# A change to a kernel

A Trainium2 kernel in Tile. Each change is traced through the code before it is run; then its result is given, and at the end why.

## The inputs

From the reference program:

~~~python
D_MODEL = 1024
BATCH = 1
SEQ = 256
DEPTH = 1
POOL_WINDOWS = (2, 4, 8, 16)
POOL_GROUPS = len(POOL_WINDOWS)
POOL_WIDTH = D_MODEL // 2
POOL_GROUP_DIM = POOL_WIDTH // POOL_GROUPS
ATTN_HEADS = 8
HEAD_DIM = 64
ATTN_WIDTH = ATTN_HEADS * HEAD_DIM
MOBA_BLOCK = 256
MOBA_TOPK = 3
MOBA_Q_CHUNK = 64
ROPE_THETA = 500000.0
ROT_DIM = HEAD_DIM // 4
N_BRANCHES = 2
IN_PROJ_WIDTH = POOL_WIDTH + 3 * ATTN_WIDTH + N_BRANCHES * D_MODEL
PEER_HEADS = 8
PEER_NKEYS = 128
PEER_EXPERTS = PEER_NKEYS * PEER_NKEYS
PEER_QDIM = 256
PEER_HALF = PEER_QDIM // 2
PEER_TOPK = 16
PEER_TOKEN_CHUNK = 128
EPS = 1e-6
NEG = -1e30
kernel_name = "hybrid_pool_moba_peer_adaln"
_drawn_inputs = setup_inputs
def setup_inputs(seed: int = 0) -> dict:
    key = jax.random.key(seed)
    ks = jax.random.split(key, 20)
    D = D_MODEL
    nrm = lambda k, shape, s: jax.random.normal(k, shape, jnp.float32) * s
    return {
        "x": nrm(ks[0], (BATCH, SEQ, D), 1.0),
        "c": nrm(ks[1], (BATCH, D), 1.0),
        "w_ada": nrm(ks[2], (DEPTH, D, 6 * D), 0.5 * D ** -0.5),
        "b_ada": nrm(ks[3], (DEPTH, 6 * D), 0.01),
        "norm_mix_g": 1.0 + nrm(ks[4], (DEPTH, D), 0.02),
        "w_in": nrm(ks[5], (DEPTH, D, IN_PROJ_WIDTH), D ** -0.5),
        "pool_w": nrm(ks[6], (DEPTH, POOL_GROUPS, POOL_GROUP_DIM, POOL_GROUP_DIM), POOL_GROUP_DIM ** -0.5),
        "pool_scale": 1.0 + nrm(ks[7], (DEPTH, POOL_WIDTH), 0.1),
        "w_branch_pool": nrm(ks[8], (DEPTH, POOL_WIDTH, D), POOL_WIDTH ** -0.5),
        "w_branch_attn": nrm(ks[9], (DEPTH, ATTN_WIDTH, D), ATTN_WIDTH ** -0.5),
        "w_out": nrm(ks[10], (DEPTH, D, D), D ** -0.5),
        "norm_ffn_g": 1.0 + nrm(ks[11], (DEPTH, D), 0.02),
        "peer_wq": nrm(ks[12], (DEPTH, D, PEER_HEADS * PEER_QDIM), D ** -0.5),
        "peer_sub_keys": nrm(ks[13], (DEPTH, PEER_HEADS, 2, PEER_NKEYS, PEER_HALF), PEER_HALF ** -0.5),
        "peer_u": nrm(ks[14], (DEPTH, PEER_EXPERTS, D), D ** -0.5),
        "peer_v": nrm(ks[15], (DEPTH, PEER_EXPERTS, D), 0.5),
        "norm_final_g": 1.0 + nrm(ks[16], (D,), 0.02),
    }
def setup_inputs(seed=0):
    import zlib
    import numpy as np
    out = dict(_drawn_inputs(seed))
    spreads = {}
    factors = {'b_ada': 4.771,
     'norm_mix_g': 8.0,
     'pool_scale': 3.198,
     'norm_ffn_g': 25.676,
     'norm_final_g': 8.698}
    for name, (base, spread) in spreads.items():
        noise = np.random.default_rng([zlib.crc32(name.encode()), seed]).standard_normal(out[name].shape)
        drawn = base * np.exp(spread * noise) if base else spread * noise
        out[name] = __import__('jax').numpy.asarray(drawn.astype(out[name].dtype))
    for name, factor in factors.items():
        out[name] = (out[name] * factor).astype(out[name].dtype)
    return out
~~~

## The kernel

This version passes the check below.

~~~python
from contextlib import ExitStack
import concourse.bass as bass
import concourse.tile as tile
from concourse import mybir
from concourse.masks import make_identity
from concourse._compat import with_exitstack
F32 = mybir.dt.float32
F32R = mybir.dt.float32r
BF16 = mybir.dt.bfloat16
I32 = mybir.dt.int32
U32 = mybir.dt.uint32
AF = mybir.ActivationFunctionType
ALU = mybir.AluOpType
AX = mybir.AxisListType
PSUM = bass.MemoryType.PSUM
P = 128
T = 256
D = 1024
KD = D // P
H = 8
DH = 64
NK = 128
TOPK = 16
WINDOWS = (2, 4, 8, 16)
EPS = 1e-6
LOWEST = -3.4028234663852886e38
CAND = [TOPK // (a + 1) for a in range(TOPK)]
NCAND = sum(CAND)
HALF = NK // 2
IW = 4
RAW = 7
END = 2
@with_exitstack
def layer_kernel(ctx: ExitStack, tc: tile.TileContext, A):
    nc = tc.nc
    V, S, G, PE = nc.vector, nc.scalar, nc.gpsimd, nc.tensor
    hid_stack = ExitStack()
    hid = hid_stack.enter_context(tc.tile_pool(name="hid", bufs=1, side="right", reuse_waits="tile"))
    const = ctx.enter_context(tc.tile_pool(name="const", bufs=1))
    keep = ctx.enter_context(tc.tile_pool(name="keep", bufs=1))
    stream = ctx.enter_context(tc.tile_pool(name="stream", bufs=2))
    serial = [0]
    def uid(s):
        serial[0] += 1
        return f"{s}_{serial[0]}"
    def load(src):
        t = stream.tile([P, 1024], F32, tag="raw", name=uid("raw"), bufs=RAW)
        nc.sync.dma_start(t, src)
        return t
    def split(t):
        hi = stream.tile([P, 1024], F32R, tag="whi", name=uid("whi"), bufs=2)
        lo = stream.tile([P, 1024], F32R, tag="wlo", name=uid("wlo"), bufs=2)
        split_into(hi, lo, t)
        return hi, lo
    def split_into(hi, lo, t):
        S.activation(hi, t, AF.Copy)
        V.tensor_tensor(lo, t, hi.bitcast(F32), op=ALU.subtract)
    def run(*gens):
        for g in gens:
            for _ in g:
                pass
    class Side:
        def __init__(self, gen):
            self.gen, self.credit, self.done = gen, 0.0, False
        def add(self, amount):
            self.credit += amount
            while self.credit > 0 and not self.done:
                try:
                    self.credit -= next(self.gen)
                except StopIteration:
                    self.done = True
        def flush(self):
            run(self.gen)
            self.done = True
    ident = const.tile([P, P], F32, name="ident")
    make_identity(nc, ident)
    ones = const.tile([P, P], F32, name="ones")
    V.memset(ones, 1.0)
    eps = const.tile([P, 1], F32, name="eps")
    V.memset(eps, EPS)
    pre_stack = ExitStack()
    pre = pre_stack.enter_context(tc.tile_pool(name="pre", bufs=1, reuse_waits="tile"))
    def const_load(name, key, shape, pool=pre):
        t = pool.tile(shape, F32, name=name)
        nc.sync.dma_start(t, A[key])
        return t
    c_act = keep.tile([P, D], F32, name="c_act")
    nc.sync.dma_start(c_act, A["c"])
    b_col = const_load("b_col", "b_col", [P, 48], keep)
    g_mix = const_load("g_mix", "g_mix", [P, KD])
    g_ffn = const_load("g_ffn", "g_ffn", [P, KD])
    g_out = const_load("g_out", "g_out", [P, KD], keep)
    xT = keep.tile([P, KD, T], F32, name="xT")
    sig = load(A["c"])
    S.activation(sig, sig, AF.Sigmoid)
    V.tensor_tensor(c_act, sig, c_act, op=ALU.mult)
    def mod_block(w, out):
        V.scalar_tensor_tensor(w, w, 1.0, c_act, op0=ALU.mult, op1=ALU.mult, accum_out=out)
    b_scale1 = pre.tile([P, KD], F32, name="b_scale1")
    V.tensor_scalar(b_scale1, b_col[:, KD : 2 * KD], 1.0, None, op0=ALU.add)
    def rstd_of(ss, pool, name):
        v = pool.tile([P, T], F32, tag="rs", name=uid(name), bufs=4)
        V.tensor_scalar(v, ss, 1.0 / D, EPS, op0=ALU.mult, op1=ALU.add)
        r = pool.tile([P, T], F32, tag="rs", name=uid(name), bufs=4)
        S.activation(r, ss, AF.Sqrt, bias=eps, scale=1.0 / D)
        V.reciprocal(r, r)
        q = pool.tile([P, T], F32, tag="rs", name=uid(name), bufs=4)
        V.tensor_tensor(q, r, r, op=ALU.mult)
        V.tensor_tensor(q, q, v, op=ALU.mult)
        V.tensor_scalar(q, q, -0.5, 1.5, op0=ALU.mult, op1=ALU.add)
        out = pool.tile([P, T], F32, tag="rs", name=uid(name), bufs=4)
        V.tensor_tensor(out, r, q, op=ALU.mult)
        return out
    h1 = hid.tile([P, KD, 2, T], F32R, name="h1")
    mix_stack = ExitStack()
    mix = mix_stack.enter_context(tc.tile_pool(name="mix", bufs=1, reuse_waits="tile"))
    with ExitStack() as st:
        first = st.enter_context(tc.tile_pool(name="first", bufs=1, side="right", reuse_waits="tile"))
        ps_in = st.enter_context(tc.tile_pool(name="ps_in", bufs=6, space=PSUM, reuse_waits="tile"))
        ps_t = st.enter_context(tc.tile_pool(name="ps_t", bufs=2, space=PSUM, reuse_waits="tile"))
        acc_in = [[ps_in.tile([P, 512], F32, tag="in", name=f"in{cc}{tt}") for tt in range(2)] for cc in range(3)]
        xn = first.tile([P, KD, T], F32, name="xn")
        mods = first.tile([P, 2, KD], F32, name="mods")
        dots = first.tile([P, 2, KD], F32, name="dots")
        V.memset(dots, 0.0)
        vw = None
        for k in range(KD):
            for sec in range(2):
                mod_block(load(A["w_mod"][sec, k]), dots[:, sec, k : k + 1])
            if k == 0:
                sq = first.tile([P, KD, T], F32, name="sq")
                ss = ps_t.tile([P, 512], F32, tag="t", name="ss1")
                for half in range(2):
                    ks = slice(4 * half, 4 * half + 4)
                    nc.sync.dma_start(xT[:, ks, :], A["x"][half])
                    S.activation(sq[:, ks, :], xT[:, ks, :], AF.Square)
                    for kk in range(4 * half, 4 * half + 4):
                        PE.matmul(ss[:, :T], ones, sq[:, kk, :], start=(kk == 0), stop=(kk == KD - 1))
                r1 = rstd_of(ss[:, :T], first, "rs1")
                for kk in range(KD):
                    V.tensor_tensor(xn[:, kk, :], xT[:, kk, :], r1, op=ALU.mult)
            V.tensor_tensor(mods[:, 0, k : k + 1], dots[:, 0, k : k + 1], b_col[:, k : k + 1], op=ALU.add)
            V.scalar_tensor_tensor(
                mods[:, 1, k : k + 1], dots[:, 1, k : k + 1], b_scale1[:, k : k + 1], g_mix[:, k : k + 1],
                op0=ALU.add, op1=ALU.mult,
            )
            f = first.tile([P, T], F32, tag="hf", name=f"h1f{k}", bufs=2)
            V.tensor_scalar(
                f, xn[:, k, :], mods[:, 1, k : k + 1], mods[:, 0, k : k + 1], op0=ALU.mult, op1=ALU.add
            )
            split_into(h1[:, k, 0, :], h1[:, k, 1, :], f)
            qkw = split(load(A["w_qk"][k]))
            if k % 2 == 0:
                vw = split(load(A["w_v"][k // 2]))
            for cc in range(3):
                hi, lo = qkw if cc < 2 else vw
                sl = slice(cc * 512, (cc + 1) * 512) if cc < 2 else slice((k % 2) * 512, (k % 2 + 1) * 512)
                for tt in range(2):
                    tl = slice(tt * P, (tt + 1) * P)
                    o = acc_in[cc][tt]
                    PE.matmul(o, h1[:, k, 0, tl], hi[:, sl], start=(k == 0), stop=False)
                    PE.matmul(o, h1[:, k, 0, tl], lo[:, sl], start=False, stop=False)
                    PE.matmul(o, h1[:, k, 1, tl], hi[:, sl], start=False, stop=(k == KD - 1))
        rope = [const_load(f"rope{tt}", f"rope{tt}", [P, 2, 8], mix) for tt in range(2)]
        qk = [mix.tile([P, 2, H, DH], F32, name=f"qk{tt}") for tt in range(2)]
        v_sb = [mix.tile([P, 512], F32, name=f"v{tt}") for tt in range(2)]
        for cc in range(2):
            for tt in range(2):
                o = qk[tt][:, cc]
                p3 = acc_in[cc][tt].rearrange("p (h d) -> p h d", h=H)
                S.activation(o, p3, AF.Copy)
                r = mix.tile([P, 4, H, 8], F32, tag="rope", name=f"rp{cc}{tt}", bufs=2)
                x12 = mix.tile([P, H, 16], F32, tag="x12", name=f"x12{cc}{tt}", bufs=2)
                V.tensor_copy(x12, o[:, :, 0:16])
                x1, x2 = x12[:, :, 0:8], x12[:, :, 8:16]
                cos = rope[tt][:, None, 0, :].to_broadcast([P, H, 8])
                sin = rope[tt][:, None, 1, :].to_broadcast([P, H, 8])
                V.tensor_tensor(r[:, 0], x1, cos, op=ALU.mult)
                V.tensor_tensor(r[:, 1], x2, sin, op=ALU.mult)
                V.tensor_tensor(r[:, 2], x1, sin, op=ALU.mult)
                V.tensor_tensor(r[:, 3], x2, cos, op=ALU.mult)
                V.tensor_tensor(o[:, :, 0:8], r[:, 0], r[:, 1], op=ALU.subtract)
                V.tensor_tensor(o[:, :, 8:16], r[:, 2], r[:, 3], op=ALU.add)
        for tt in range(2):
            S.activation(v_sb[tt], acc_in[2][tt], AF.Copy)
    post_stack = ExitStack()
    post = post_stack.enter_context(tc.tile_pool(name="post", bufs=1, side="right", reuse_waits="tile"))
    ps_stack = ExitStack()
    psum = ps_stack.enter_context(tc.tile_pool(name="psum", bufs=8, space=PSUM, reuse_waits="tile"))
    def bank(name):
        return psum.tile([P, 512], F32, tag="p", name=uid(name))
    def product(o, hi, lo, hT, ks, off=0, n=T):
        last = len(ks) - 1
        for j, k in enumerate(ks):
            sl = slice((off + j) * P, (off + j + 1) * P)
            PE.matmul(o, hi[:, sl], hT[:, k, 0, 0:n], start=(j == 0), stop=False)
            PE.matmul(o, hi[:, sl], hT[:, k, 1, 0:n], start=False, stop=False)
            PE.matmul(o, lo[:, sl], hT[:, k, 0, 0:n], start=False, stop=(j == last))
    mod_cols = {}
    def mod_section(sec):
        out = keep.tile([P, KD], F32, name=f"col{sec}")
        V.memset(out, 0.0)
        for k in range(KD):
            mod_block(load(A["w_mod"][sec, k]), out[:, k : k + 1])
            yield 1
        V.tensor_tensor(out, out, b_col[:, sec * KD : (sec + 1) * KD], op=ALU.add)
        mod_cols[sec] = out
    def mod_sections():
        yield from mod_section(2)
        yield from mod_section(4)
        yield from mod_section(3)
    mods_side = Side(mod_sections())
    u_sb = [mix.tile([P, 512], F32, name=f"u{tt}") for tt in range(2)]
    ps_u = [bank(f"u{tt}") for tt in range(2)]
    for k2 in range(4):
        hi, lo = split(load(A["w_u"][k2]))
        for kk in range(2):
            k = 2 * k2 + kk
            sl = slice(kk * 512, (kk + 1) * 512)
            for tt in range(2):
                tl = slice(tt * P, (tt + 1) * P)
                PE.matmul(ps_u[tt], h1[:, k, 0, tl], hi[:, sl], start=(k == 0), stop=False)
                PE.matmul(ps_u[tt], h1[:, k, 0, tl], lo[:, sl], start=False, stop=False)
                PE.matmul(ps_u[tt], h1[:, k, 1, tl], hi[:, sl], start=False, stop=(k == KD - 1))
    for tt in range(2):
        S.activation(u_sb[tt], ps_u[tt], AF.Copy)
    mask = const_load("mask", "mask", [P, T], mix)
    band = [const_load(f"band{s}", f"band{s}", [P, 4, T - s * P], mix) for s in range(2)]
    pool_w = const_load("pool_w", "pool_w", [P, 4, P], mix)
    pool_scale = const_load("pool_scale", "pool_scale", [P, 4], mix)
    att = post.tile([P, 4, 2, T], F32R, name="att")
    pooled = post.tile([P, 4, 2, T], F32R, name="pooled")
    def attention():
        qkT = [mix.tile([P, 4, T], F32, name=f"qkT{s}") for s in range(2)]
        for pr in range(4):
            for s in range(2):
                ps = bank(f"qkT{s}{pr}")
                for tt in range(2):
                    PE.transpose(
                        ps[:, tt * P : (tt + 1) * P],
                        qk[tt][:, s, 2 * pr : 2 * pr + 2, :].rearrange("p h d -> p (h d)"),
                        ident,
                    )
                S.activation(qkT[s][:, pr, :], ps[:, :T], AF.Copy)
                yield 1
        prob = [mix.tile([P, H, (tt + 1) * P], F32, name=f"prob{tt}") for tt in range(2)]
        nmxs = []
        for qt in (1, 0):
            n = (qt + 1) * P
            for p2 in range(2):
                for j in range(2):
                    ps = bank(f"sc{qt}{p2}{j}")
                    rows = slice(j * DH, (j + 1) * DH)
                    for q in range(2):
                        PE.matmul(
                            ps[:, q * n : (q + 1) * n],
                            qkT[0][rows, 2 * p2 + q, qt * P : (qt + 1) * P],
                            qkT[1][rows, 2 * p2 + q, 0:n],
                            start=True,
                            stop=True,
                        )
                    V.tensor_tensor(
                        prob[qt][:, 4 * p2 + j : 4 * p2 + 4 : 2, :],
                        ps[:, 0 : 2 * n].rearrange("p (q n) -> p q n", q=2),
                        mask[:, None, T - n :].to_broadcast([P, 2, n]),
                        op=ALU.add,
                    )
                    yield 1
            mx = mix.tile([P, H], F32, tag="mx", name=f"mx{qt}", bufs=2)
            V.tensor_reduce(mx, prob[qt], axis=AX.X, op=ALU.max)
            nmx = mix.tile([P, H], F32, tag="nmx", name=f"nmx{qt}", bufs=2)
            V.tensor_scalar(nmx, mx, -(DH**-0.5), None, op0=ALU.mult)
            nmxs.append(nmx)
            yield 1
        for qt, nmx in zip((1, 0), nmxs):
            n = (qt + 1) * P
            zs = mix.tile([P, H], F32, tag="zs", name=f"zs{qt}", bufs=2)
            for h in range(H):
                S.activation(
                    prob[qt][:, h, :], prob[qt][:, h, :], AF.Exp,
                    bias=nmx[:, h : h + 1], scale=DH**-0.5, accum_out=zs[:, h : h + 1],
                )
            rz = mix.tile([P, H], F32, tag="rz", name=f"rz{qt}", bufs=2)
            V.reciprocal(rz, zs)
            V.tensor_tensor(prob[qt], prob[qt], rz[:, :, None].to_broadcast([P, H, n]), op=ALU.mult)
            yield 1
        for pr in range(4):
            po = bank(f"pv{pr}")
            for j in range(2):
                h = 2 * pr + j
                ps = bank(f"pT{h}")
                PE.transpose(ps[:, 0:P], prob[0][:, h, :], ident)
                PE.transpose(ps[:, P : 2 * P], prob[1][:, h, 0:P], ident)
                PE.transpose(ps[:, 2 * P : 3 * P], prob[1][:, h, P : 2 * P], ident)
                pT = mix.tile([P, 3 * P], F32, tag="pT", name=f"pTs{h}", bufs=2)
                S.activation(pT, ps[:, : 3 * P], AF.Copy)
                rows = slice(j * DH, (j + 1) * DH)
                cols = slice(h * DH, (h + 1) * DH)
                yield 1
                PE.matmul(po[rows, 0:T], v_sb[0][:, cols], pT[:, 0:T], start=True, stop=False)
                PE.matmul(po[rows, P:T], v_sb[1][:, cols], pT[:, T:], start=False, stop=True)
            split_into(att[:, pr, 0, :], att[:, pr, 1, :], po[:, :T])
            yield 1
    def pooling():
        for g in range(4):
            cols = slice(g * P, (g + 1) * P)
            ps = bank(f"diff{g}")
            PE.matmul(ps[:, 0:T], u_sb[0][:, cols], band[0][:, g, :], start=True, stop=False)
            PE.matmul(ps[:, P:T], u_sb[1][:, cols], band[1][:, g, :], start=False, stop=True)
            diff = mix.tile([P, T], F32, tag="diff", name=f"diffs{g}", bufs=2)
            S.activation(diff, ps[:, :T], AF.Copy)
            yield 1
            ps2 = bank(f"mix{g}")
            PE.matmul(ps2[:, 0:T], pool_w[:, g, :], diff, start=True, stop=True)
            mixed = mix.tile([P, T], F32, tag="mixed", name=f"mixed{g}", bufs=2)
            V.tensor_scalar(mixed, ps2[:, :T], pool_scale[:, g : g + 1], None, op0=ALU.mult)
            split_into(pooled[:, g, 0, :], pooled[:, g, 1, :], mixed)
            yield 1
    def mixers():
        yield from attention()
        yield from pooling()
    zero = pre.tile([P, 512], F32, name="zero")
    V.memset(zero, 0.0)
    def clear():
        for tt in range(2):
            for q in range(8):
                nc.sync.dma_start(
                    A["wt"][tt][:, 16 * q : 16 * q + 16, :].rearrange("j (a b) t -> j a (b t)", a=4),
                    zero[:, None, :].to_broadcast([P, 4, 512]),
                )
                yield 1
    clear_side = Side(clear())
    side = Side(mixers())
    gate = post.tile([P, 16, T], F32, name="gate")
    for m in range(16):
        hi, lo = split(load(A["w_gate"][m]))
        ps = bank(f"gate{m}")
        product(ps[:, :T], hi, lo, h1, range(KD))
        S.activation(gate[:, m, :], ps[:, :T], AF.Sigmoid)
        side.add(3)
        mods_side.add(1)
        clear_side.add(0.25)
    side.flush()
    mix_stack.close()
    merged = post.tile([P, KD, 2, T], F32R, name="merged")
    for m in range(KD):
        hi, lo = split(load(A["w_branch"][m]))
        parts = []
        for b, src in enumerate((pooled, att)):
            ps = bank(f"br{m}_{b}")
            product(ps[:, :T], hi, lo, src, range(4), off=4 * b)
            t = post.tile([P, T], F32, tag="br", name=f"br{m}{b}s", bufs=4)
            V.tensor_tensor(t, ps[:, :T], gate[:, 8 * b + m, :], op=ALU.mult)
            parts.append(t)
        V.tensor_tensor(parts[0], parts[0], parts[1], op=ALU.add)
        split_into(merged[:, m, 0, :], merged[:, m, 1, :], parts[0])
        mods_side.add(1)
    warm = post.tile([P, 1], F32, name="warm")
    S.activation(warm, eps, AF.Sqrt)
    ss2 = bank("ss2")
    for m in range(KD):
        hi, lo = split(load(A["w_out"][m]))
        ps = bank(f"out{m}")
        product(ps[:, :T], hi, lo, merged, range(KD))
        V.scalar_tensor_tensor(
            xT[:, m, :], ps[:, :T], mod_cols[2][:, m : m + 1], xT[:, m, :], op0=ALU.mult, op1=ALU.add
        )
        sq = post.tile([P, T], F32, tag="sq2", name=f"sq2{m}", bufs=2)
        S.activation(sq, xT[:, m, :], AF.Square)
        PE.matmul(ss2[:, :T], ones, sq, start=(m == 0), stop=(m == KD - 1))
        mods_side.add(2)
    mods_side.flush()
    h2 = h1
    gs2 = post.tile([P, KD], F32, name="gs2")
    V.scalar_tensor_tensor(gs2, mod_cols[4], 1.0, g_ffn, op0=ALU.add, op1=ALU.mult)
    r2 = rstd_of(ss2[:, :T], post, "rs2")
    for k in range(KD):
        y = post.tile([P, T], F32, tag="h2y", name=f"h2y{k}", bufs=2)
        V.tensor_tensor(y, xT[:, k, :], r2, op=ALU.mult)
        f = post.tile([P, T], F32, tag="h2f", name=f"h2f{k}", bufs=2)
        sc, bi = gs2[:, k : k + 1], mod_cols[3][:, k : k + 1]
        S.activation(f, y, AF.Identity, bias=bi, scale=sc)
        S.activation(h2[:, k, 0, :], f, AF.Copy)
        V.tensor_tensor(h2[:, k, 1, :], f, h2[:, k, 0, :].bitcast(F32), op=ALU.subtract)
    post_stack.close()
    pre_stack.close()
    big = ctx.enter_context(tc.tile_pool(name="big", bufs=1, reuse_waits="tile"))
    act = big.tile([P, NK, T], F32, name="act")
    tail = act[:, HALF:, :].rearrange("p i t -> p (i t)")
    used = [0]
    def scratch(*shape, dtype=F32):
        n = 1
        for d in shape:
            n *= d
        t = tail[:, used[0] : used[0] + n]
        used[0] += n
        assert used[0] <= (NK - HALF) * T
        if dtype != F32:
            t = t.bitcast(dtype)
        if len(shape) > 1:
            names = "abcd"[: len(shape)]
            t = t.rearrange(
                f"p ({' '.join(names)}) -> p {' '.join(names)}", **{n: d for n, d in zip(names, shape)}
            )
        return t
    pos = const.tile([P, NCAND], F32, name="pos")
    G.iota(pos, pattern=[[1, NCAND]], base=0, channel_multiplier=0, allow_small_or_imprecise_dtypes=True)
    scores = [scratch(2 * H, NK) for tt in range(2)]
    sv = [scratch(H, 2, TOPK) for tt in range(2)]
    si = [scratch(H, 2, TOPK, dtype=U32) for tt in range(2)]
    s2s = [scratch(NK) for _ in range(4)]
    sf = scratch(H, 2, TOPK)
    cand, cexp = scratch(H, NCAND), scratch(H, NCAND)
    cv, cf, ef = (scratch(H, TOPK) for _ in range(3))
    ci = scratch(H, TOPK, dtype=U32)
    c2s = [scratch(NCAND) for _ in range(2)]
    eqs = [scratch(TOPK, NCAND) for _ in range(2)]
    ei = scratch(3, P, dtype=I32)
    gz = scratch(2, H)
    def halves(tt, ms):
        s = scores[tt]
        for m in ms:
            v = sv[tt][:, m // 2, m % 2, :]
            ix = si[tt][:, m // 2, m % 2, :]
            s2 = s2s[m % 4]
            V.max(v[:, 0:8], s[:, m, :])
            V.max_index(ix[:, 0:8], v[:, 0:8], s[:, m, :])
            yield 0.4
            V.match_replace(s2, v[:, 0:8], s[:, m, :], LOWEST)
            V.max(v[:, 8:16], s2)
            V.max_index(ix[:, 8:16], v[:, 8:16], s2)
            yield 0.7
    def candidates(out, a_of, b_of, op):
        o = 0
        for a, n in enumerate(CAND):
            V.tensor_tensor(
                out[:, :, o : o + n],
                a_of[:, :, a : a + 1].to_broadcast([P, H, n]),
                b_of[:, :, 0:n],
                op=op,
            )
            o += n
            yield 0.12
    def pairs(tt):
        gw = g_w[tt].rearrange("p (h k) -> p h k", h=H)
        V.tensor_copy(sf, si[tt])
        V.tensor_scalar(sf[:, :, 0, :], sf[:, :, 0, :], float(NK), None, op0=ALU.mult)
        yield 0.5
        yield from candidates(cand, sv[tt][:, :, 0, :], sv[tt][:, :, 1, :], ALU.add)
        yield from candidates(cexp, sf[:, :, 0, :], sf[:, :, 1, :], ALU.add)
        for h in range(H):
            V.max(cv[:, h, 0:8], cand[:, h, :])
            V.max_index(ci[:, h, 0:8], cv[:, h, 0:8], cand[:, h, :])
            c2 = c2s[h % 2]
            V.match_replace(c2, cv[:, h, 0:8], cand[:, h, :], LOWEST)
            V.max(cv[:, h, 8:16], c2)
            V.max_index(ci[:, h, 8:16], cv[:, h, 8:16], c2)
            yield 0.7
        V.tensor_copy(cf, ci)
        V.tensor_tensor(gw, cv, cv[:, :, 0:1].to_broadcast([P, H, TOPK]), op=ALU.subtract)
        S.activation(gw, gw, AF.Exp)
        V.tensor_reduce(gz[:, 0], gw, axis=AX.X, op=ALU.add)
        V.reciprocal(gz[:, 1], gz[:, 0])
        V.tensor_tensor(gw, gw, gz[:, 1, :, None].to_broadcast([P, H, TOPK]), op=ALU.mult)
        yield 1.0
        for h in range(H):
            eq = eqs[h % 2]
            V.tensor_tensor(
                eq,
                cf[:, h, :, None].to_broadcast([P, TOPK, NCAND]),
                pos[:, None, :].to_broadcast([P, TOPK, NCAND]),
                op=ALU.is_equal,
            )
            yield 0.9
            V.tensor_tensor(eq, eq, cexp[:, h, None, :].to_broadcast([P, TOPK, NCAND]), op=ALU.mult)
            yield 0.9
            V.tensor_reduce(ef[:, h, :], eq, axis=AX.X, op=ALU.add)
            yield 0.9
        V.tensor_copy(ei[:, 0, :], ef.rearrange("p h k -> p (h k)"))
        V.tensor_scalar(
            ei[:, 1, :], ei[:, 0, :], NK - 1, 14, op0=ALU.bitwise_and, op1=ALU.logical_shift_left
        )
        V.tensor_scalar(
            ei[:, 2, :], ei[:, 0, :], 7, 7, op0=ALU.logical_shift_right, op1=ALU.logical_shift_left
        )
        V.tensor_tensor(ei[:, 1, :], ei[:, 1, :], ei[:, 2, :], op=ALU.bitwise_or)
        V.tensor_tensor(g_at[tt], ei[:, 1, :], token.to_broadcast([P, P]), op=ALU.bitwise_or)
        yield 0.8
        place(tt)
    g_at = [keep.tile([P, P], I32, name=f"g_at{tt}") for tt in range(2)]
    g_w = [keep.tile([P, P], F32, name=f"g_w{tt}") for tt in range(2)]
    token = keep.tile([P, 1], I32, name="token")
    G.iota(token, pattern=[[0, 1]], base=0, channel_multiplier=1)
    def place(tt):
        rows = A["wt"][tt].rearrange("j i (t o) -> (j i t) o", o=1)
        for h in range(H):
            mine = []
            for s in range(h * TOPK, (h + 1) * TOPK):
                d = G.indirect_dma_start(
                    out=rows, out_offset=bass.IndirectOffsetOnAxis(ap=g_at[tt][:, s : s + 1], axis=0),
                    in_=g_w[tt][:, s : s + 1], in_offset=None, compute_op=ALU.add,
                )
                for e in mine:
                    tc.declare_no_dep(d.ins, e.ins, reason="experts of one head differ, and so do tokens")
                mine.append(d)
    keys = [load(A["keys"][s]) for s in range(2)]
    def chain(*gens):
        for g in gens:
            yield from g
    side = Side(iter(()))
    for m4 in range(4):
        ps_s = [bank(f"s{m4}{tt}") for tt in range(2)]
        for m2 in range(2):
            ws = [split(load(A["w_q"][4 * m4 + 2 * m2 + j])) for j in range(2)]
            ps_q = [bank(f"q{m4}{m2}{j}") for j in range(2)]
            if m4 == 0 and m2 == 0:
                for k in range(KD):
                    for (hi, lo), ps in zip(ws, ps_q):
                        sl = slice(k * P, (k + 1) * P)
                        PE.matmul(ps[:, :T], hi[:, sl], h2[:, k, 0, :], start=(k == 0), stop=False)
                        PE.matmul(ps[:, :T], hi[:, sl], h2[:, k, 1, :], start=False, stop=False)
                        PE.matmul(ps[:, :T], lo[:, sl], h2[:, k, 0, :], start=False, stop=(k == KD - 1))
            for j in range(2):
                mm = 2 * m2 + j
                m = 4 * m4 + mm
                if m > 1:
                    product(ps_q[j][:, :T], *ws[j], h2, range(KD))
                qT = stream.tile([P, T], F32, tag="qT", name=f"qT{m}", bufs=2)
                S.activation(qT, ps_q[j][:, :T], AF.Copy)
                for tt in range(2):
                    PE.matmul(
                        ps_s[tt][:, mm * P : (mm + 1) * P],
                        qT[:, tt * P : (tt + 1) * P],
                        keys[m // 8][:, (m % 8) * P : (m % 8 + 1) * P],
                        start=True,
                        stop=True,
                    )
                side.add(2.0)
                clear_side.add(0.75)
        for tt in range(2):
            S.activation(
                scores[tt][:, 4 * m4 : 4 * m4 + 4, :],
                ps_s[tt].rearrange("p (m n) -> p m n", m=4),
                AF.Copy,
            )
        side = Side(chain(side.gen, halves(1, range(4 * m4, 4 * m4 + 4)), halves(0, range(4 * m4, 4 * m4 + 4))))
    side = Side(chain(side.gen, pairs(1), pairs(0), mod_section(5)))
    for i in range(NK):
        if i == HALF:
            side.flush()
        hi, lo = split(load(A["u"][i]))
        ps = bank("u")
        for k in range(KD):
            sl = slice(k * P, (k + 1) * P)
            PE.matmul(ps, hi[:, sl], h2[:, k, :, :], start=(k == 0), stop=False)
            PE.matmul(ps[:, T:], lo[:, sl], h2[:, k, 0, :], start=False, stop=(k == KD - 1))
        rest = stream.tile([P, T], F32, tag="qT", name=uid("rest"), bufs=2)
        S.activation(rest, ps[:, T:], AF.Copy)
        V.tensor_tensor(rest, ps[:, :T], rest, op=ALU.add)
        S.activation(act[:, i, :], rest, AF.Gelu)
        side.add(1.4)
    hid_stack.close()
    late = ctx.enter_context(tc.tile_pool(name="late", bufs=2, side="right", reuse_waits="tile"))
    acc = [bank(f"acc{m}") for m in range(KD)]
    warm2 = late.tile([P, 1], F32, name="warm2", bufs=1)
    S.activation(warm2, eps, AF.Sqrt)
    last = []
    def v_step(i, m, hi, lo, w):
        sl = slice(m * P, (m + 1) * P)
        PE.matmul(acc[m], hi[:, sl], w, start=(i == 0), stop=False)
        PE.matmul(acc[m][:, T:], lo[:, sl], w[:, 0, :], start=False, stop=(i == NK - 1))
    for i in range(NK):
        if i % IW == 0:
            wt = late.tile([P, 2, IW, P], F32, tag="wt", name=uid("wt"))
            for tt in range(2):
                nc.sync.dma_start(wt[:, tt], A["wt"][tt][:, i : i + IW, :])
        hi, lo = split(load(A["v"][i]))
        a2 = act[:, i, :].rearrange("p (a t) -> p a t", a=2)
        V.tensor_tensor(a2, a2, wt[:, :, i % IW, :], op=ALU.mult)
        w = late.tile([P, 2, T], F32R, tag="w", name=uid("w"))
        split_into(w[:, 0, :], w[:, 1, :], act[:, i, :])
        if i < NK - END:
            for m in range(KD):
                v_step(i, m, hi, lo, w)
        else:
            last.append((i, hi, lo, w))
    gate2 = mod_cols[5]
    for m in range(KD):
        for i, hi, lo, w in last:
            v_step(i, m, hi, lo, w)
        for o in (acc[m][:, :T], acc[m][:, T:]):
            V.scalar_tensor_tensor(
                xT[:, m, :], o, gate2[:, m : m + 1], xT[:, m, :], op0=ALU.mult, op1=ALU.add
            )
        if m == 0:
            ss3 = bank("ss3")
        sq = late.tile([P, T], F32, tag="sq3", name=uid("sq3"))
        S.activation(sq, xT[:, m, :], AF.Square)
        PE.matmul(ss3[:, :T], ones, sq, start=(m == 0), stop=(m == KD - 1))
    r3 = rstd_of(ss3[:, :T], late, "rs3")
    for m2 in range(4):
        for m in range(2 * m2, 2 * m2 + 2):
            V.scalar_tensor_tensor(xT[:, m, :], xT[:, m, :], g_out[:, m : m + 1], r3, op0=ALU.mult, op1=ALU.mult)
        nc.sync.dma_start(A["out"][m2], xT[:, 2 * m2 : 2 * m2 + 2, :])
    ps_stack.close()
def _arrays(inputs):
    import numpy as np
    f = {k: np.asarray(v) for k, v in inputs.items()}
    c = np.ascontiguousarray
    def row_tiles(w):
        n = w.shape[1] // 512
        return c(w.reshape(4, 2, P, n, 512).transpose(3, 0, 2, 1, 4).reshape(n, 4, P, 1024))
    def col_tiles(w):
        k, n = w.shape[0] // P, w.shape[1] // P
        return c(w.reshape(k, P, n, P).transpose(2, 1, 0, 3).reshape(n, P, k * P))
    def cols(v):
        return c(v.reshape(-1, P).T)
    w_in = f["w_in"][0]
    w_ada = f["w_ada"][0]
    half = 8
    inv = np.float32(500000.0) ** (-np.arange(half, dtype=np.float32) / np.float32(half))
    ang = np.arange(T, dtype=np.float32)[:, None] * inv[None, :]
    rope = np.stack([np.cos(ang), np.sin(ang)], axis=1).astype(np.float32)
    mask = np.zeros((P, T), np.float32)
    mask[:, P:][np.triu_indices(P, 1)] = -1e30
    band = np.zeros((T, 4, T), np.float32)
    for g, w in enumerate(WINDOWS):
        for t in range(T):
            lo = max(t + 1 - w, 0)
            band[lo : t + 1, g, t] = np.float32(1.0) / np.float32(t + 1 - lo)
            band[t, g, t] -= np.float32(1.0)
    arrays = {
        "x": c(f["x"][0].T.reshape(2, 4, P, T).transpose(0, 2, 1, 3)),
        "c": c(np.broadcast_to(f["c"], (P, D))),
        "b_col": cols(f["b_ada"][0]),
        "g_mix": cols(f["norm_mix_g"][0]),
        "g_ffn": cols(f["norm_ffn_g"][0]),
        "g_out": cols(f["norm_final_g"]),
        "w_mod": c(w_ada.T.reshape(6, KD, P, D)),
        "w_qk": c(w_in[:, 512:1536].reshape(KD, P, 1024)),
        "w_v": row_tiles(w_in[:, 1536:2048])[0],
        "w_u": row_tiles(w_in[:, :512])[0],
        "w_gate": col_tiles(w_in[:, 2048:]),
        "w_branch": col_tiles(np.concatenate([f["w_branch_pool"][0], f["w_branch_attn"][0]], axis=0)),
        "w_out": col_tiles(f["w_out"][0]),
        "w_q": col_tiles(f["peer_wq"][0]),
        "keys": c(f["peer_sub_keys"][0].transpose(3, 0, 1, 2).reshape(P, 2, 1024).transpose(1, 0, 2)),
        "pool_w": c(f["pool_w"][0].transpose(1, 0, 2)),
        "pool_scale": cols(f["pool_scale"][0]),
        "u": c(f["peer_u"][0].reshape(NK, NK, KD, P).transpose(0, 3, 2, 1).reshape(NK, P, D)),
        "v": c(f["peer_v"][0].reshape(NK, NK, D)),
        "rope0": c(rope[:P]),
        "rope1": c(rope[P:]),
        "mask": mask,
        "band0": c(band[:P]),
        "band1": c(band[P:, :, P:]),
    }
    return arrays
def kernel(**inputs):
    import numpy as np
    import concourse.bacc as bacc
    from concourse.bass_utils import run_bass_kernel_spmd
    nc = bacc.Bacc("TRN2", target_bir_lowering=False, num_devices=1)
    arrays, aps = {}, {}
    for name, a in _arrays(inputs).items():
        arrays[f"in_{name}"] = a
        aps[name] = nc.dram_tensor(f"in_{name}", a.shape, mybir.dt.from_np(a.dtype), kind="ExternalInput").ap()
    aps["wt"] = [nc.dram_tensor(f"wt{tt}", (NK, NK, P), F32, kind="Internal").ap() for tt in range(2)]
    aps["out"] = nc.dram_tensor("out_y", (4, P, 2, T), F32, kind="ExternalOutput").ap()
    with tile.TileContext(nc) as tc:
        layer_kernel(tc, aps)
    r = run_bass_kernel_spmd(nc, [arrays], core_ids=[0])
    y = np.asarray(r.results[0]["out_y"])
    return np.ascontiguousarray(y.transpose(0, 2, 1, 3).reshape(D, T).T).reshape(1, T, D)
~~~

## The check

Each version is built for the chip and then run in the instruction-level simulator with its race detector on. The run must end, and the outputs must be finite and agree with the reference within bounds. A version can fail by a data race, a semaphore race, a deadlock, NaN or inf, wrong values, a read of memory that it has not written, or a refusal by the build. The simulator fills memory that was never written with NaN and refuses most reads of bytes that still belong to an earlier tile. Tile gives a tile its slot at its first write; tiles of one tag take their slots in the order in which the code first writes them, while other ready work may be reordered; a deadlock over slots is found when the kernel is built.

## Change 1, to the kernel above

~~~diff
--- before.py
+++ after.py
@@ -30,6 +30,7 @@
 IW = 4
 RAW = 7
 END = 2
+HG = 2
 @with_exitstack
 def layer_kernel(ctx: ExitStack, tc: tile.TileContext, A):
     nc = tc.nc
@@ -85,15 +86,15 @@
         nc.sync.dma_start(t, A[key])
         return t
     c_act = keep.tile([P, D], F32, name="c_act")
-    nc.sync.dma_start(c_act, A["c"])
     b_col = const_load("b_col", "b_col", [P, 48], keep)
     g_mix = const_load("g_mix", "g_mix", [P, KD])
     g_ffn = const_load("g_ffn", "g_ffn", [P, KD])
     g_out = const_load("g_out", "g_out", [P, KD], keep)
     xT = keep.tile([P, KD, T], F32, name="xT")
-    sig = load(A["c"])
-    S.activation(sig, sig, AF.Sigmoid)
-    V.tensor_tensor(c_act, sig, c_act, op=ALU.mult)
+    c_in = load(A["c"])
+    sig = stream.tile([P, 1024], F32, tag="raw", name=uid("raw"), bufs=RAW)
+    S.activation(sig, c_in, AF.Sigmoid)
+    V.tensor_tensor(c_act, sig, c_in, op=ALU.mult)
     def mod_block(w, out):
         V.scalar_tensor_tensor(w, w, 1.0, c_act, op0=ALU.mult, op1=ALU.mult, accum_out=out)
     b_scale1 = pre.tile([P, KD], F32, name="b_scale1")
@@ -138,7 +139,7 @@
                         PE.matmul(ss[:, :T], ones, sq[:, kk, :], start=(kk == 0), stop=(kk == KD - 1))
                 r1 = rstd_of(ss[:, :T], first, "rs1")
                 for kk in range(KD):
-                    V.tensor_tensor(xn[:, kk, :], xT[:, kk, :], r1, op=ALU.mult)
+                    G.tensor_tensor(xn[:, kk, :], xT[:, kk, :], r1, op=ALU.mult)
             V.tensor_tensor(mods[:, 0, k : k + 1], dots[:, 0, k : k + 1], b_col[:, k : k + 1], op=ALU.add)
             V.scalar_tensor_tensor(
                 mods[:, 1, k : k + 1], dots[:, 1, k : k + 1], b_scale1[:, k : k + 1], g_mix[:, k : k + 1],
@@ -339,7 +340,7 @@
         S.activation(gate[:, m, :], ps[:, :T], AF.Sigmoid)
         side.add(3)
         mods_side.add(1)
-        clear_side.add(0.25)
+        clear_side.add(0.1)
     side.flush()
     mix_stack.close()
     merged = post.tile([P, KD, 2, T], F32R, name="merged")
@@ -430,25 +431,33 @@
             V.max(v[:, 8:16], s2)
             V.max_index(ix[:, 8:16], v[:, 8:16], s2)
             yield 0.7
-    def candidates(out, a_of, b_of, op):
-        o = 0
-        for a, n in enumerate(CAND):
+    def candidates(out, a_of, b_of):
+        o, a = 0, 0
+        while a < TOPK:
+            n, e = CAND[a], a + 1
+            while e < TOPK and CAND[e] == n:
+                e += 1
             V.tensor_tensor(
-                out[:, :, o : o + n],
-                a_of[:, :, a : a + 1].to_broadcast([P, H, n]),
-                b_of[:, :, 0:n],
-                op=op,
+                out[:, :, o : o + n * (e - a)].rearrange("p h (a b) -> p h a b", b=n),
+                a_of[:, :, a:e, None].to_broadcast([P, H, e - a, n]),
+                b_of[:, :, None, 0:n].to_broadcast([P, H, e - a, n]),
+                op=ALU.add,
             )
-            o += n
-            yield 0.12
+            o, a = o + n * (e - a), e
+            yield 0.2
     def pairs(tt):
-        gw = g_w[tt].rearrange("p (h k) -> p h k", h=H)
         V.tensor_copy(sf, si[tt])
         V.tensor_scalar(sf[:, :, 0, :], sf[:, :, 0, :], float(NK), None, op0=ALU.mult)
         yield 0.5
-        yield from candidates(cand, sv[tt][:, :, 0, :], sv[tt][:, :, 1, :], ALU.add)
-        yield from candidates(cexp, sf[:, :, 0, :], sf[:, :, 1, :], ALU.add)
-        for h in range(H):
+        yield from candidates(cand, sv[tt][:, :, 0, :], sv[tt][:, :, 1, :])
+        yield from candidates(cexp, sf[:, :, 0, :], sf[:, :, 1, :])
+        for h0 in range(0, H, HG):
+            yield from best(tt, h0)
+    def best(tt, h0):
+        hs = slice(h0, h0 + HG)
+        n = HG * TOPK
+        sl = slice(h0 * TOPK, h0 * TOPK + n)
+        for h in range(h0, h0 + HG):
             V.max(cv[:, h, 0:8], cand[:, h, :])
             V.max_index(ci[:, h, 0:8], cv[:, h, 0:8], cand[:, h, :])
             c2 = c2s[h % 2]
@@ -456,14 +465,15 @@
             V.max(cv[:, h, 8:16], c2)
             V.max_index(ci[:, h, 8:16], cv[:, h, 8:16], c2)
             yield 0.7
-        V.tensor_copy(cf, ci)
-        V.tensor_tensor(gw, cv, cv[:, :, 0:1].to_broadcast([P, H, TOPK]), op=ALU.subtract)
+        gw = g_w[tt][:, sl].rearrange("p (h k) -> p h k", h=HG)
+        V.tensor_copy(cf[:, hs], ci[:, hs])
+        V.tensor_tensor(gw, cv[:, hs], cv[:, hs, 0:1].to_broadcast([P, HG, TOPK]), op=ALU.subtract)
         S.activation(gw, gw, AF.Exp)
-        V.tensor_reduce(gz[:, 0], gw, axis=AX.X, op=ALU.add)
-        V.reciprocal(gz[:, 1], gz[:, 0])
-        V.tensor_tensor(gw, gw, gz[:, 1, :, None].to_broadcast([P, H, TOPK]), op=ALU.mult)
-        yield 1.0
-        for h in range(H):
+        V.tensor_reduce(gz[:, 0, hs], gw, axis=AX.X, op=ALU.add)
+        V.reciprocal(gz[:, 1, hs], gz[:, 0, hs])
+        V.tensor_tensor(gw, gw, gz[:, 1, hs, None].to_broadcast([P, HG, TOPK]), op=ALU.mult)
+        yield 0.7
+        for h in range(h0, h0 + HG):
             eq = eqs[h % 2]
             V.tensor_tensor(
                 eq,
@@ -476,24 +486,21 @@
             yield 0.9
             V.tensor_reduce(ef[:, h, :], eq, axis=AX.X, op=ALU.add)
             yield 0.9
-        V.tensor_copy(ei[:, 0, :], ef.rearrange("p h k -> p (h k)"))
-        V.tensor_scalar(
-            ei[:, 1, :], ei[:, 0, :], NK - 1, 14, op0=ALU.bitwise_and, op1=ALU.logical_shift_left
-        )
-        V.tensor_scalar(
-            ei[:, 2, :], ei[:, 0, :], 7, 7, op0=ALU.logical_shift_right, op1=ALU.logical_shift_left
-        )
-        V.tensor_tensor(ei[:, 1, :], ei[:, 1, :], ei[:, 2, :], op=ALU.bitwise_or)
-        V.tensor_tensor(g_at[tt], ei[:, 1, :], token.to_broadcast([P, P]), op=ALU.bitwise_or)
-        yield 0.8
-        place(tt)
+        e = ei[:, :, sl]
+        V.tensor_copy(e[:, 0], ef[:, hs].rearrange("p h k -> p (h k)"))
+        V.tensor_scalar(e[:, 1], e[:, 0], NK - 1, 14, op0=ALU.bitwise_and, op1=ALU.logical_shift_left)
+        V.tensor_scalar(e[:, 2], e[:, 0], 7, 7, op0=ALU.logical_shift_right, op1=ALU.logical_shift_left)
+        V.tensor_tensor(e[:, 1], e[:, 1], e[:, 2], op=ALU.bitwise_or)
+        V.tensor_tensor(g_at[tt][:, sl], e[:, 1], token.to_broadcast([P, n]), op=ALU.bitwise_or)
+        place(tt, h0)
+        yield 0.6
     g_at = [keep.tile([P, P], I32, name=f"g_at{tt}") for tt in range(2)]
     g_w = [keep.tile([P, P], F32, name=f"g_w{tt}") for tt in range(2)]
     token = keep.tile([P, 1], I32, name="token")
     G.iota(token, pattern=[[0, 1]], base=0, channel_multiplier=1)
-    def place(tt):
+    def place(tt, h0):
         rows = A["wt"][tt].rearrange("j i (t o) -> (j i t) o", o=1)
-        for h in range(H):
+        for h in range(h0, h0 + HG):
             mine = []
             for s in range(h * TOPK, (h + 1) * TOPK):
                 d = G.indirect_dma_start(
@@ -536,7 +543,7 @@
                         stop=True,
                     )
                 side.add(2.0)
-                clear_side.add(0.75)
+                clear_side.add(0.8)
         for tt in range(2):
             S.activation(
                 scores[tt][:, 4 * m4 : 4 * m4 + 4, :],
@@ -544,20 +551,15 @@
                 AF.Copy,
             )
         side = Side(chain(side.gen, halves(1, range(4 * m4, 4 * m4 + 4)), halves(0, range(4 * m4, 4 * m4 + 4))))
+    clear_side.flush()
     side = Side(chain(side.gen, pairs(1), pairs(0), mod_section(5)))
     for i in range(NK):
         if i == HALF:
             side.flush()
         hi, lo = split(load(A["u"][i]))
         ps = bank("u")
-        for k in range(KD):
-            sl = slice(k * P, (k + 1) * P)
-            PE.matmul(ps, hi[:, sl], h2[:, k, :, :], start=(k == 0), stop=False)
-            PE.matmul(ps[:, T:], lo[:, sl], h2[:, k, 0, :], start=False, stop=(k == KD - 1))
-        rest = stream.tile([P, T], F32, tag="qT", name=uid("rest"), bufs=2)
-        S.activation(rest, ps[:, T:], AF.Copy)
-        V.tensor_tensor(rest, ps[:, :T], rest, op=ALU.add)
-        S.activation(act[:, i, :], rest, AF.Gelu)
+        product(ps[:, :T], hi, lo, h2, range(KD))
+        S.activation(act[:, i, :], ps[:, :T], AF.Gelu)
         side.add(1.4)
     hid_stack.close()
     late = ctx.enter_context(tc.tile_pool(name="late", bufs=2, side="right", reuse_waits="tile"))
~~~

### Trace

1. The hunks in order.
 - `HG = 2` is a new constant.
 - `c` is loaded once, into a "raw" tile `c_in`. `sig` becomes a second "raw" tile and `c_act` is now written only by the Vector multiply.
 - `xn[:, kk, :]` is produced by `G.tensor_tensor` instead of `V`.
 - The clear credit in the gate loop goes from 0.25 to 0.1.
 - `candidates` joins equal-length runs of `CAND` and uses views with three free dimensions.
 - `pairs` hands groups of two heads to the new `best`, which slices `cf, ci, cv, gz, ef, ei, g_at, g_w`.
 - `place` takes `h0` and scatters two heads per call.
 - The clear credit in the query loop goes from 0.75 to 0.8, and `clear_side.flush()` follows that loop.
 - The `u` loop uses `product` on `ps[:, :T]` and applies Gelu straight from PSUM. The `rest` tile goes.

2. The `c` hunk. `c_in = load(A["c"])` writes all 1024 columns by DMA. `S.activation(sig, c_in, AF.Sigmoid)` writes `sig`, and `V.tensor_tensor(c_act, sig, c_in, op=ALU.mult)` writes `c_act`. Is `c_act` read before it exists? Its readers are the `mod_block` calls, which come later in the code. Slots: `c_in` is first of 7, `sig` second, and the `w_mod` loads follow. `sig` depends only on `c_in`, and neither waits on a later raw tile, so no slot cycle exists. The value is c·sigmoid(c), as before.

3. `G.tensor_tensor(xn[:, kk, :], xT[:, kk, :], r1, op=ALU.mult)`. Can GpSimd reach all three operands? The Trainium skill's PSUM page bars GpSimd from PSUM. `xn` is in `first`, `xT` in `keep`, and `r1` is the `out` tile of `rstd_of`, in `first` with tag "rs"; all are SBUF. `ss`, which is PSUM, is read only by `V.tensor_scalar` and `S.activation` inside `rstd_of`. The "rs" tag has 4 slots and this call takes exactly 4, with no later user in `first`, so `r1` is not displaced. The eight instructions write disjoint slices and read nothing another of them wrote, so the read-after-write hazard between Q7 cores does not arise. The reader `V.tensor_scalar(f, xn[:, k, :], ...)` is a tracked cross-engine dependency. Closed.

4. Clear counts. `add` takes a step whenever credit is above 0. In the gate loop: m=0 gives 0.1, one step, credit −0.9. Nine further additions bring credit to about 0, so step 2 falls at m=9 or m=10 depending on rounding. At the end the credit is about −0.4, from 1.6 in and 2 out. The query loop adds 16 × 0.8 = 12.8, for a total of 14.4 and therefore 15 steps. The generator has 16. The flush runs the sixteenth; without it the last strip, `wt[1][:, 112:128, :]`, would stay unwritten. The flush stands before `side = Side(chain(..., pairs(1), ...))`, so every `place` follows every clear in code order, and the DRAM accesses to `A["wt"]` are ordered as write then accumulate.

5. `zero` lives in `pre`, and `pre_stack.close()` precedes the query loop. Do late clears read bytes that `act` has taken? `pre` holds three 32-byte tiles ahead of `zero`, so `zero` falls near the start of the pool, and if `big` begins there `act[:, 0]` to `act[:, 2]` cover it. Those rows are first written by Gelu in the `u` loop, after the flush in code order. The earlier writes into `act` are the scratch views, all in `tail = act[:, HALF:, :]`, 64 KiB further on.

6. The slot of `act` is taken at the first scores write, so could that wait on clears written later? A tile's release depends on all its accessors, so the scores write at the end of m4=0 may wait for every clear. By then 2 steps plus about 3 of the query loop's have been written and about 11 remain; before, 7 had been and 9 remained, so the situation is not a new kind. Is there a cycle? A clear reads `zero` and writes a distinct strip of `wt`; it needs no `act`, no raw slot and no PSUM bank. It is ready work that can be issued ahead of loads stalled on "raw". The flushed sixteenth clear has the same operands and the same freedom. No cycle is formed.

7. `candidates`. `CAND` is 16, 8, 5, 4, 3, 2, 2, 2, then eight 1s. The first trip is a=0, n=16, e=1, writing columns 0:16. The trips 8, 5, 4, 3 write 16:24, 24:29, 29:33, 33:36. The middle trip is a=5, n=2, e=8, covering 36:42 as 3×2. The last is a=8, n=1, e=16, covering 42:50 as 8×1. The total is 50 = `NCAND`. Inside a run, column `o + (a'−a)·n + b` holds a_of[a'] + b_of[b], the same position as before, so ties keep their order.
 Is the shape legal? Each operand is partition plus [8, e−a, n], which is three free dimensions. The Trainium skill's Vector page on scalar operands names the tensor-tensor layout as three 3-D patterns, and its SBUF page carries partitions apart in the channel count. The pattern therefore fits. Broadcasts `a_of[:, :, a:e, None]` and `b_of[:, :, None, 0:n]` expand only size-1 dimensions.

8. `best`, for h0=0, 2, 4, 6. `hs` is h0:h0+2, n=32, and `sl` is 0:32, 32:64, 64:96, 96:128. `cv[:, h]` and `ci[:, h]` for both heads are filled by the top loop before `V.tensor_copy(cf[:, hs], ci[:, hs])`. `gw` is [128, 2, 16]; the reduction writes `gz[:, 0, hs]` as [128, 2], the reciprocal writes `gz[:, 1, hs]`, and that broadcasts to [128, 2, 16].
 `ef[:, hs]` is written for both heads before the copy to `e[:, 0]`, which is 32 wide; head stride is 16, so the merge is contiguous. The shifts act on `e[:, 1]` and `e[:, 2]`, I32 as before. `g_at[tt][:, sl]` gets 32 columns with `token.to_broadcast([P, n])`. No name `n` or `sl` is rebound between. All data of a group are per head, so splitting changes no value. Within the side work, `cand` and `cexp` are overwritten only by `pairs(0)`, after all four groups of `pairs(1)`.

9. `place(tt, h0)` scatters columns h·16 to h·16+15 for two heads, exactly those in `sl`. Are accumulating DMAs left unordered? The DMA page warns that accumulates on the same bytes can lose additions. `declare_no_dep` applies only inside `mine`, which is reset per head. There the 16 experts differ and tokens differ by partition, so addresses are distinct. Head 2 in the next call still depends on head 1 through `rows`. Later Vector writes go to other columns of `g_at` and `g_w`. The set of scatters is unchanged: 4 calls × 2 heads × 16.

10. The `u` loop. `product` with off=0 and n=256 issues for each k hi·h2[k,0], hi·h2[k,1], lo·h2[k,0], start at j=0 only, stop on the last lo at j=7. Formerly the left half held hi·h2[0], the right half the other two, and they were then added. The sum is the same three products. One group uses the bank, so the zero-region rule is not strained. Gelu reads 256 fp32 columns and writes `act[:, i, :]`; nothing reads columns T:512 now. At i=64 `side.flush()` still precedes writes into `tail`. `qT` keeps its tag with fewer tiles, and no SBUF use grows.

11. Weighing. No step left a fault open. The riskiest access is the flushed clear reading `zero` after its pool was closed; it is closed by the release of `zero` depending on all its accessors, this clear included, and by its independence of every contended slot. Next is the three-free-dimension add, which the 3-D patterns admit. The forecast is a pass.

Verdict before the run: it passes the check (chance of passing: 89 in 100).

### Result

The version passed the check.

## Why change 1 passed

A near version produced NaN or inf:

~~~text
NonfiniteError: wt1 has 65536 nan elements, 100%
~~~

From that version to this one:

~~~diff
--- before.py
+++ after.py
@@ -544,5 +544,5 @@
                     )
                 side.add(2.0)
-                clear_side.add(0.7)
+                clear_side.add(0.8)
         for tt in range(2):
             S.activation(
@@ -552,4 +552,5 @@
             )
         side = Side(chain(side.gen, halves(1, range(4 * m4, 4 * m4 + 4)), halves(0, range(4 * m4, 4 * m4 + 4))))
+    clear_side.flush()
     side = Side(chain(side.gen, pairs(1), pairs(0), mod_section(5)))
     for i in range(NK):
~~~

`clear()` must issue 16 strips before the scatters start, because `place` adds into `A["wt"]` with `compute_op=ALU.add` and never initialises it. `Side.add` takes one strip whenever credit is above 0, so the number issued is the total credit rounded up.

Near version: 16 × 0.1 + 16 × 0.7 = 12.8, which is 13 strips: all eight of `wt[0]`, then five of `wt[1]`. Strips q = 5, 6, 7, which are `wt[1][:, 80:128, :]`, were never written, and no flush ran them. The message fits one load `A["wt"][tt][:, i : i + IW, :]`: 128 × 4 × 128 = 65536 elements, all NaN. That access is likely, since the message names only `wt1`; the first such load in code order is i = 80. Adding to NaN leaves NaN.

This version: 1.6 + 12.8 = 14.4 gives 15 strips, and `clear_side.flush()` issues the sixteenth, `wt[1][:, 112:128, :]`. The flush stands before `pairs(1)` is chained, so every scatter follows every clear. The credit 0.8 alone would still leave one strip unwritten. Before the change, 16 × 0.25 + 16 × 0.75 = 16 covered all strips exactly.

The rule comes from the code (accumulate needs an initialised destination) and from the check's NaN fill of unwritten memory.

The trace in hindsight. The forecast was right. Step 4 decided it: 15 strips from credit, with the flush running the sixteenth, and it named the strip that would otherwise stay unwritten. Recomputed counts (5 clears by the end of m4=0, 50 candidates, 4 "rs" slots) agree. Step 5 rested on a guess about where `big` begins, and step 6 on the builder's freedom to reorder ready clears; the pass settles that this build finds no slot cycle, and in the simulator that the late reads of `zero` met no other tile's data. The three-free-dimension add was accepted by build and simulator; a chip run is not run.

To carry over. When a change alters the credit that paces a side generator initialising a DRAM buffer for accumulating DMAs, total the credit against the number of steps, and check that a flush placed before the first accumulate runs whatever remains.
